# A change to a kernel

A Trainium2 kernel in raw Bass. Each change is traced through the code before it is run; then its result is given, and at the end why.

## The inputs

From the reference program:

~~~python
D_MODEL = 1024
BATCH = 1
SEQ = 256
DEPTH = 2
GRID_W = 64
CTX_LEN = 256
N_MIXERS = 3
D_FF = 4 * D_MODEL
DEEPNORM_ALPHA = (2 * DEPTH) ** 0.25
DEEPNORM_BETA = (8 * DEPTH) ** -0.25
LN_EPS = 1e-5
RMS_EPS = 1e-6
GLA_HEADS = 4
GLA_DK = D_MODEL // 2
GLA_DV = D_MODEL
GLA_HK = GLA_DK // GLA_HEADS
GLA_HV = GLA_DV // GLA_HEADS
GLA_RANK = 16
GLA_GATE_NORM = 16.0
GLA_CHUNK = 64
GLA_IN = 2 * GLA_DK + 2 * GLA_DV + 2 * GLA_RANK
SSD_DI = 2 * D_MODEL
SSD_HEADDIM = 64
SSD_HEADS = SSD_DI // SSD_HEADDIM
SSD_GROUPS = 8
SSD_REP = SSD_HEADS // SSD_GROUPS
SSD_STATE = 128
SSD_CONV = 5
SSD_CHUNK = 64
SSD_GN = SSD_GROUPS * SSD_STATE
SSD_CONV_DIM = SSD_DI + 2 * SSD_GN
SSD_IN = SSD_DI + SSD_CONV_DIM + 2 * SSD_HEADS
HY_ORDER = 2
HY_SHORT = 3
HY_EMB = 33
HY_FW = 64
HY_DECAY_TARGET = 1e-2
HY_FAST_DECAY = 0.3
HY_SLOW_DECAY = 1.5
HY_FILTER_GAIN = 0.05
HEAD_DIM = 64
N_SLOTS = D_MODEL // HEAD_DIM
CONV_CH = D_MODEL // 2
CONV_W = 3
NA_HEADS = N_SLOTS // 2
NA_ROWS = 8
def setup_inputs(seed=0):
    out = dict(first_inputs(seed))
    for name, value in second_inputs(seed + 1).items():
        if name != "x":
            out[name + "_2"] = value
    return out
def setup_inputs(seed=0):
    import zlib
    import numpy as np
    out = dict(_drawn_inputs(seed))
    spreads = {}
    factors = {'gla_b_a2': 3.145,
     'gla_norm': 6.79,
     'ssd_conv_b': 6.527,
     'ssd_d': 5.824,
     'ssd_norm': 6.71,
     'ev_q_g_2': 8.0,
     'ev_k_g_2': 8.0,
     'ev_rpb_2': 8.0,
     'od_cq_g_2': 8.0,
     'od_ck_g_2': 8.0,
     'od_sink_2': 8.0,
     'od_dq_g_2': 8.0,
     'od_dk_g_2': 8.0,
     'od_lam_q2_2': 8.0,
     'od_lam_k2_2': 8.0,
     'od_subln_g_2': 4.792}
    for name, (base, spread) in spreads.items():
        noise = np.random.default_rng([zlib.crc32(name.encode()), seed]).standard_normal(out[name].shape)
        drawn = base * np.exp(spread * noise) if base else spread * noise
        out[name] = jnp.asarray(drawn.astype(out[name].dtype))
    for name, factor in factors.items():
        out[name] = (out[name] * factor).astype(out[name].dtype)
    return out
~~~

## The kernel

This version passes the check below. Parts that the changes do not touch are left out, as marked.

~~~python
from contextlib import ExitStack
import itertools
import math
import numpy as np
import concourse.bass as bass
from concourse import mybir
F32 = mybir.dt.float32
ALU = mybir.AluOpType
ACT = mybir.ActivationFunctionType
AX = mybir.AxisListType
P = 128
EXP_LN = "natural_log_exp_and_others"
D = 1024
KD = D // P
LAT = 256
CTX = 256
TOK = LAT + CTX
# ... lines 18 to 20 left out
NBANK = 6
SLOTS = 4
SLOT = 4096
NEG = -1e30
ARENA = 23936
# ... lines 26 to 32 stand in the diff
    c[:, C_ID:C_ID + P] = np.eye(P)
    c[:, C_TRIF:C_TRIF + P] = i[:, None] <= i[None, :]
# ... lines 35 to 65 left out
class Signal:
    def __init__(self, sem):
        self.sem, self.made, self.seen = sem, 0, {}
# ... lines 69 to 71 left out
    def taken(self, who, n=1):
        self.seen[who] = self.seen.get(who, 0) + n
        return self.sem, self.seen[who]
    def passed(self, who, n=1):
        self.seen[who] = self.seen.get(who, 0) + n
class Chain:
    def __init__(self, eng, sem):
        self.eng, self.sem, self.n = eng, sem, 0
# ... lines 80 to 83 left out
    def wait(self, n=None):
        self.eng.wait_ge(self.sem, self.n if n is None else n)
class Banks:
    def __init__(self, banks, full, free):
        self.banks, self.full_sem, self.free_sem, self.base = banks, full, free, 0
        self.count = len(free)
# ... lines 90 to 96 left out
    def full(self, eng, i):
        eng.wait_ge(self.full_sem, self.base + i + 1)
        return self.banks[(self.base + i) % self.count]
    def freed(self, eng, i):
        g = self.base + i
        eng.wait_ge(self.free_sem[g % self.count], g // self.count + 1)
    def release(self, eng, i):
        eng.drain().then_inc(*self.free(i))
    def free(self, i):
        return self.free_sem[(self.base + i) % self.count], 1
class Weights:
    def __init__(self, slots, landed):
        self.slots, self.landed, self.plan, self.done = slots, landed, [], []
        self.dmas = [0] * SLOTS
    def block(self, pe, pieces, kt):
        n = len(self.plan)
        self.plan.append((pieces, kt))
        self.dmas[n % SLOTS] += len(pieces)
        pe.wait_ge(self.landed[n % SLOTS], 16 * self.dmas[n % SLOTS])
        return self.view(n)
# ... lines 117 to 120 left out
    def view(self, n):
        pieces, kt = self.plan[n]
        cols = sum(p.shape[-1] for p in pieces)
        return self.slots[n % SLOTS][:, 0:kt * cols].rearrange("p (k c) -> p k c", k=kt)
    def used(self, sem, count):
        self.done.append((sem, count))
class Ring:
    def __init__(self, landed):
        self.landed, self.dmas = landed, [0] * len(landed)
        self.plan, self.done, self.vacant, self.second_pass = [], [], {}, None
# ... lines 131 to 138 left out
    def block(self, pe, pieces, kt):
        n = len(self.plan)
        at = self.place(kt * sum(p.shape[-1] for p in pieces))
        self.plan.append((pieces, kt, at))
        self.dmas[n % len(self.landed)] += len(pieces)
        pe.wait_ge(self.landed[n % len(self.landed)], 16 * self.dmas[n % len(self.landed)])
        return self.view(n)
    def view(self, n):
        return self.plan[n][2][1].rearrange("p (k c) -> p k c", k=self.plan[n][1])
    def used(self, sem, count):
        self.done.append((sem, count))
    def overlapped(self, n):
        name, _, a, b = self.plan[n][2]
# ... lines 152 to 160 left out
def build(nc, I, out, stop=None):
    ctx = ExitStack()
    with ctx:
        def sb(name, shape):
            return ctx.enter_context(nc.sbuf_tensor(name, shape, F32))
        def sem(name):
            return ctx.enter_context(nc.semaphore(name))
# ... lines 168 to 172 left out
        arena = sb("arena", [P, ARENA])
# ... lines 174 to 180 left out
        banks_t = [ctx.enter_context(nc.psum_tensor(f"bank{i}", [P, 512], F32)) for i in range(NBANK)]
# ... lines 182 to 187 left out
        full_sem = sem("products")
        free_sem = [sem(f"bank_free{i}") for i in range(NBANK)]
        W = Weights(slots, [sem(f"weights_landed{i}") for i in range(SLOTS)])
        signals = {}
        BLOCKS = 11
        R = Ring([sem(f"rows_landed{i}") for i in range(BLOCKS)])
        def S(name):
            if name not in signals:
                signals[name] = Signal(sem(name))
            return signals[name]
# ... lines 198 to 204 left out
        rows, col = [], {}
# ... lines 206 to 229 left out
        NT = -(-NR // P)
# ... lines 231 to 277 left out
        ada_cols_bank, ada_rows_bank = banks_t[NBANK], banks_t[NBANK + 1]
# ... lines 279 to 428 left out
        even_guest = (rooms(arena_at(11264, D), arena_at(12288, D))[0:2] + rooms(arena_at(0, D))[0:1],
                      condition_rows(arena_at(21760, 2 * D), both_sides))
# ... lines 431 to 558 left out
        class Norm:
            def __init__(self, ln, m, q, T, snake, rms=False):
                self.ln, self.m, self.q, self.T, self.snake, self.rms = ln, m, q, T, snake, rms
                self.sides = 2 if T == TOK and not rms else 1
                self.products = 1 if ln is None else 2 + rms
                self.at, self.acc, self.sq = KD, n_acc, rl
            def tile(self, eng, B, k):
                B.freed(eng, k)
# ... lines 567 to 590 left out
            def dve_tile(self, dve, B, ch, k):
# ... lines 592 to 601 left out
                if k:
# ... lines 603 to 605 left out
                    dve.wait_ge(S("sq_used").sem, S("sq_used").made)
# ... lines 607 to 632 left out
            def root(self, act, ch, src, T, **kw):
                ch.wait(ch(act.activation(rstds[0][:, 0:T], src, ACT.Ln, **kw)))
                act.activation(rstds[0][:, 0:T], rstds[0][:, 0:T], ACT.Exp, scale=-0.5).then_inc(*S("root").given())
            def dve_end(self, dve, B, ch):
# ... lines 637 to 656 left out
                for k in range(KD):
# ... lines 658 to 661 left out
                    if self.sides == 2:
                        dve.wait_ge(S("normed").sem, S("normed").made)
# ... lines 664 to 668 left out
            def dve_rms(self, dve, ch, T):
                for k in range(KD):
                    dve.tensor_tensor(uT[:, k, 0:T], hT[:, k, 0:T], rstds[0][:, 0:T], ALU.mult)\
                       .then_inc(*S("normed").given())
                    if T == TOK:
                        dve.wait_ge(S("normed").sem, S("normed").made)
# ... lines 675 to 684 left out
            def act_end(self, act, B, ch):
# ... lines 686 to 695 left out
                if not self.rms:
                    self.act_modulate(act, hT)
                    act.wait_ge(S("u_lat").sem, S("u_lat").made)
# ... lines 699 to 718 left out
        def feature_major(pe, B, i, w, c0, x, kt, t0, t1, m=P, ready=None):
# ... lines 720 to 727 left out
        def first_features(pe, B, tiles, T):
            T = T if isinstance(T, tuple) else (T,) * len(tiles)
            both = max(T) == TOK
            banks = [B.empty(pe, i) for i, w, c0, m in tiles]
            for k in range(KD):
# ... lines 733 to 735 left out
                for (i, w, c0, m), bank, t in zip(tiles, banks, T):
# ... lines 737 to 739 left out
        def token_major(pe, B, i, w, c0, c1, x, kt, t):
            bank = B.empty(pe, i)
            for k in range(kt):
                ins = pe.matmul(bank[:, 0:c1 - c0], x[:, k, t * P:t * P + P], w[:, k, c0:c1], start=(k == 0),
                                stop=(k == kt - 1))
# ... lines 745 to 752 stand in the diff
                self.x, self.kt, self.m, self.q, self.T, self.snake = x, kt, m, q, T, snake
# ... lines 754 to 765 stand in the diff
                if self.norm:
                    self.norm.act_begin(act)
# ... lines 768 to 772 left out
            def dve(self, dve, B, ch):
                if self.norm:
                    self.norm.dve_begin(dve, ch)
                    self.norm.dve_ctx_sums(dve, ch)
                if self.gated:
# ... lines 778 to 783 stand in the diff
                    y = bank[:, 0:LAT]
                    if self.gated:
# ... lines 786 to 791 left out
                    elif self.snake:
# ... lines 793 to 803 left out
        class Tiles:
            def __init__(self, v):
                u, n = v.shape[1] // 2, v.shape[2] // 2
                self.u, self.n = u, n
                self.c11, self.c12 = v[:, 0:u, 0:n], v[:, 0:u, n:2 * n]
                self.c21, self.c22 = v[:, u:2 * u, 0:n], v[:, u:2 * u, n:2 * n]
                self.second = v[:, u:2 * u, :].rearrange("p u (s t) -> p u s t", s=2)
# ... lines 811 to 814 left out
        class Seven:
            ORDER = ("11", "12", "S1", "22", "S2", "S4", "S3")
            TOKENS = {"S1": 1, "22": 2, "S3": 1}
            def __init__(self, x, at, room=None):
                kt, T = x.shape[1], x.shape[2]
                h, n = kt // 2, T // 2
                room = room or h * n
                self.h, self.n = h, n
                self.x11, self.x12 = x[:, 0:h, 0:n], x[:, 0:h, n:T]
                self.x21, self.x22 = x[:, h:kt, 0:n], x[:, h:kt, n:T]
                self.t1, (self.t2, self.t3, self.t4) = self.x12, (arena_at(at + i * room, h, n) for i in range(3))
                self.right = {"11": self.x11, "12": self.x21, "S1": self.t1, "22": self.t4, "S2": self.t2, "S4": self.x22,
                              "S3": self.t3}
# ... lines 828 to 831 left out
            def token_sum(self, dve, step):
                made = S("token_sums")
                if step > 1:
                    dve.wait_ge(made.sem, made.made)
                out, a, b = {1: (self.t1, self.x12, self.x11), 2: (self.t2, self.x22, self.t1),
                             4: (self.t4, self.t2, self.x21), 3: (self.t3, self.t2, self.x11)}[step]
                dve.tensor_tensor(out, a, b, ALU.subtract).then_inc(*made.given())
# ... lines 839 to 858 left out
            def pool(pool, B, w, at):
                made = S("weight_sums")
                a11, a12, a21, a22 = Seven.blocks(w)
                c = a11.shape[2] // 2
                def halves_of(out, x, y, op):
                    pool.tensor_tensor(out[:, :, 0:c], x[:, :, 0:c], y[:, :, 0:c], op)
                    pool.tensor_tensor(out[:, :, c:2 * c], x[:, :, c:2 * c], y[:, :, c:2 * c], op)\
                        .then_inc(*made.given())
                halves_of(a21, a21, a22, ALU.add)
                B.full(pool, at("11"))
                pool.wait_ge(made.sem, made.made)
                halves_of(a11, a21, a11, ALU.subtract)
                B.full(pool, at("12"))
                pool.wait_ge(made.sem, made.made)
# ... lines 873 to 904 left out
        class Hidden(Stage):
# ... lines 906 to 918 left out
            def made(self, tiles):
                return S("hid_done").sem, self.quads_before + -(-tiles // 4)
            def pe_units(self, pe, B, columns):
                views = {}
                for i, (q, name) in enumerate(self.order):
# ... lines 924 to 930 left out
                    if name == "S3":
                        W.used(full_sem, B.base + i + 1)
# ... lines 933 to 946 left out
            def __init__(self, w1, T, guest=None, ctx=False):
                self.guest, self.ctx, self.w1 = guest, ctx, w1
                self.lay(T, 32, 8, 32 * T)
                self.products = 56 + (KD if ctx else 0)
# ... lines 951 to 990 left out
            def __init__(self, w1, w3, T, guest=None):
                self.guest = guest
                nf = w1.shape[1] // P
                self.w = (w1, w3)
                self.quad = [(c, min(4, nf - c)) for c in range(0, nf, 4)]
                self.lay(T, nf, 2 * len(self.quad), nf * T + 4 * T)
                self.other = arena_at(nf * T, 4, T)
                self.products = len(self.order)
# ... lines 999 to 1037 left out
            def __init__(self, w, src, m, q, norm, guest=None):
                self.w, self.src, self.m, self.q, self.norm, self.guest = w, src, m, q, norm, guest
                self.T, kt = src.T, src.hid.shape[1]
                cut = 2 * -(-kt // 4)
                self.chunks = [(0, cut), (cut, kt)]
                self.sevens = [Seven(src.hid[:, a:b, :], kt * self.T, cut // 2 * self.T // 2) for a, b in self.chunks]
                self.order = [(c, u, name) for c in range(2) for u in range(self.NU) for name in Seven.ORDER]
                self.index = {ev: i for i, ev in enumerate(self.order)}
                self.products = len(self.order) + norm.products
                self.blocks = []
                self.before = sum(2 * s.NU for s in down_stages)
                down_stages.append(self)
                norm.at, norm.tile = len(self.order), self.tile_done
                norm.acc = [arena_at(512 * i, TOK) for i in range(2)]
                norm.sq = [arena_at(1024 + 512 * i, TOK) for i in range(2)]
                self.out = halves[:, :, 0:self.T]
# ... lines 1054 to 1090 left out
            def add(self, dve, j, f, s, cols):
                return dve.scalar_tensor_tensor(out=hT[:, f, cols], in0=self.out[:, j, cols],
                                                scalar=self.m[:, 8 * self.q + f, s:s + 1], in1=hT[:, f, cols], op0=ALU.mult,
                                                op1=ALU.add)
# ... lines 1095 to 1166 left out
            def __init__(self, guest):
                self.guest = guest
# ... lines 1169 to 1246 left out
        class GlaScan(Stage):
# ... lines 1248 to 1251 left out
            def __init__(self):
                order = []
                for s in range(6):
                    order += [("score", s, 0), ("turn", s, 0), ("out", s, 0), ("out", s, 1), ("kv", s, 0), ("kv", s, 1)]
                    order += [("sum", s - 1, 0)] if s - 1 in self.gates else []
                order += [("score", 6, 0), ("score", 7, 0), ("out", 6, 0), ("out", 6, 1), ("out", 7, 0), ("out", 7, 1),
                          ("sum", 6, 0), ("sum", 7, 0)]
                self.order = order
                self.index = {ev: i for i, ev in enumerate(order)}
                self.products = len(order)
# ... lines 1262 to 1426 left out
            def dve(self, dve, B, ch):
                self.ends(dve, ch, 1)
                for s, (z, t, n) in enumerate(self.steps):
# ... lines 1430 to 1454 left out
                    for b in range(2 if n < 3 else 0):
                        i = self.index["kv", s, b]
                        bank = B.full(dve, i)
                        for j in range(2):
                            h = 2 * b + j
                            src = bank[:, j * 256:j * 256 + 256]
# ... lines 1461 to 1471 left out
        NG = 8
        s_z = arena_at(0, 16, LAT)
        s_y = arena_at(4096, 16, LAT)
# ... lines 1475 to 1490 left out
        s_el, s_lw = (s_tot[:, 256 * i:256 * i + 256].rearrange("p (t h) -> p t h", t=4) for i in range(2))
        s_square = [arena_at(11168 + 512 * i, 2, LAT) for i in range(2)]
# ... lines 1493 to 1503 stand in the diff
                order = [("project", 0, j) for j in range(4)] + [("dt", 0, 0), ("convolve", 0, 0), ("decay", 0, 0)]
                def order_has(kind, n):
                    return (kind, n, 0) in order
                z, gated, summed = gates(self.Z_START), 0, 0
# ... lines 1508 to 1510 left out
                for g in range(NG):
# ... lines 1512 to 1517 left out
                    order += [("silu", g, 3), ("turn", g, 2), ("turn", g, 3), ("decays", k0, 0), ("decays", k0 + 1, 0)]
                    order += [("turn", g, 0), ("turn", g, 1), ("products", k0, 0), ("products", k0 + 1, 0)]
                    order += [("state", k0, 0), ("decays", k0 + 2, 0), ("state", k0 + 1, 0), ("decays", k0 + 3, 0)]
                    order += [("sums", k0 + 4, 0), ("products", k0 + 2, 0), ("products", k0 + 3, 0), ("overlap", g, 0)]
                    order += [("sums", k0 + 5, 0), ("state", k0 + 2, 0), ("state", k0 + 3, 0)]
                    order += [("decays", k0 + 4, 0), ("decays", k0 + 5, 0)]
                    if g == NG - 1:
                        z = gates(self.Z_LAST)
                    for n in range(4, 8):
# ... lines 1527 to 1538 stand in the diff
                            order += [("gate", gated, 0)]
                            gated += 1
                        if n in (5, 7) and order_has("gate", summed):
                            order += [("total", summed, 0)]
# ... lines 1543 to 1548 stand in the diff
                    kind, k, _ = ev
                    count = dict(project=1, dt=1, cum=2, z=1, turn=1, overlap=1, sums=1).get(kind, 0)
                    if kind == "products":
# ... lines 1552 to 1557 left out
            def tile(self, g, j):
                return [2 * g, 2 * g + 1, 16 + g, 24 + g][j]
# ... lines 1560 to 1564 left out
            def pe(self, pe, B):
                w_in = I["ssd_w_in"][0]
                w = None
                for ev in self.order:
                    kind, k, j = ev
                    i = self.index.get(ev)
                    if kind == "project":
# ... lines 1572 to 1579 left out
                        if j == 3:
                            W.used(full_sem, B.base + i + 1)
                    if kind == "dt":
# ... lines 1583 to 1589 left out
                        W.used(full_sem, B.base + i + 1)
                    if kind == "z":
                        w_z = W.block(pe, [w_in[:, k * P:k * P + P]], KD)
                        feature_major(pe, B, i, w_z, 0, uT, KD, 0, LAT)
                        W.used(full_sem, B.base + i + 1)
# ... lines 1595 to 1626 left out
                    if kind == "products":
# ... lines 1628 to 1641 left out
                            i += 1
                        if n < 6:
# ... lines 1644 to 1649 stand in the diff
                            ins = pe.matmul(ada_cols_bank[:, 0:LAT], one, s_square[k % 2][:, f, :], start=(k == f == 0),
                                            stop=(k == NG - 1 and f == 1))
                        ins.then_inc(*S("gate_summed").given())
            def act(self, act, B, ch):
                ch.wait(ch(act.activation(alog[:, :], alog[:, :], ACT.Exp)))
                for ev in self.order:
# ... lines 1656 to 1698 left out
                    if kind == "gate":
# ... lines 1700 to 1706 left out
                        act.wait_ge(S("squares").sem, S("squares").made)
                        for f in (2 * k, 2 * k + 1):
                            act.activation(s_y[:, f, :], s_y[:, f, :], ACT.Copy, scale=vc("ssd_norm", f))\
                               .then_inc(*S("gated").given())
                act.wait_ge(*S("gate_summed").taken("act", 2))
                ch.wait(ch(act.activation(s_root, ada_cols_bank[:, 0:LAT], ACT.Ln, scale=1.0 / 2048, bias=eps_col[RMS_EPS])))
# ... lines 1713 to 1819 left out
        m_y = arena_at(0, KD, TOK)
# ... lines 1821 to 1846 left out
        class EvenProject(Stage):
            joined = True
            FLIPS = [(raw, first, heads, c) for raw, first, heads in m_braw for c in range(0, heads * 384, 512)]
            def __init__(self, guest):
                self.guest = guest
                order = [("q", j) for j in range(4)]
                for j in range(4):
                    order += [("k", j), ("sum", j)]
                for j in range(4):
                    order += [("b", j), ("sum", 4 + j)]
                for j in range(4):
                    order += [("c", j), ("flip", 2 * j), ("flip", 2 * j + 1)]
                order += [("u", j) for j in range(4)] + [("v", j) for j in range(4)]
                order = [ev for ev in order if ev[0] != "flip" or ev[1] < len(self.FLIPS)]
                self.order, self.index = order, {ev: i for i, ev in enumerate(order)}
                self.products = len(order)
            def head(self, n):
                return (m_q if n < 4 else m_k)[:, n % 4, :], "ev_q_g_2" if n < 4 else "ev_k_g_2"
            def pe(self, pe, B):
                S("rstd_used").passed("pe", 8)
                w_in, first = I["ev_w_in_2"][0], dict(b=0, c=512, u=1024, q=1536, k=2048, v=2560)
                for i, (kind, j) in enumerate(self.order):
# ... lines 1869 to 1877 left out
                    elif kind == "flip":
                        raw, _, heads, c = self.FLIPS[j]
                        if j == 0:
                            pe.wait_ge(S("moe_loads").sem, 16 * 16)
                        src = raw.rearrange("p h m c -> p (h m c)")[:, c:min(c + 512, heads * 384)]
# ... lines 1883 to 1887 left out
                    if kind in first and j == 3:
                        W.used(full_sem, B.base + i + 1)
            def act(self, act, B, ch):
                t = I["ev_rpb_2"]
                for b in range(2):
                    for raw, first, heads in m_braw:
                        for h in range(heads):
                            src = bass.AP(tensor=t.tensor, offset=(first + h) * 15 * 31 + (5 - b) * 31 + 15 - 63,
                                          ap=[[1, GRID], [31, 6], [1, GRID]])
                            act.dma_start(raw[64 * b:64 * b + 64, h, :, :], src).then_inc(S("moe_loads").sem, 16)
# ... lines 1898 to 1913 left out
            def dve(self, dve, B, ch):
                dve_link(ch, dve.memset(arena[:, 15872:15872 + 8 * (LAT + 2)], 0.0))
                for i, (kind, j) in enumerate(self.order):
# ... lines 1917 to 1919 left out
                    if kind in "qk":
                        x, _ = self.head(j if kind == "q" else 4 + j)
                        dve.tensor_copy(x, B.full(dve, i)[:, :]).then_inc(*S("head").given())
                        B.release(dve, i)
                    if kind == "sum":
                        x, gain = self.head(j)
# ... lines 1926 to 1936 left out
                    if kind == "u":
# ... lines 1938 to 1949 left out
                        dve_link(ch, dve.tensor_tensor(m_y[:, j, :], m_y[:, j, :], m_g[:, j, :], ALU.mult))
                    if kind == "v" and j % 2 == 0:
                        bank = B.full(dve, i)
                        dve.tensor_copy(m_v[:, j, 0:512], bank[:, :]).then_inc(*B.free(i))
        LAM_INIT = 0.8 - 0.6 * math.exp(-0.3)
# ... lines 1955 to 1975 stand in the diff
            def scored(self, n):
                if n >= len(self.items):
                    return []
                return [n] if not self.paired(n) else [] if n % 2 else [n, n + 1]
            def pair_pe(self, pe, B, n):
                its = self.items[n:n + 2]
                banks = [B.empty(pe, self.order["s", n + a, 0]) for a in range(2)]
# ... lines 1983 to 1990 left out
                for it, bank in zip(its, banks):
# ... lines 1992 to 1995 left out
            def stats(self, n, j):
                o = 12 * (n % 4) + 6 * j
# ... lines 1998 to 2003 stand in the diff
                        if n % 2 == 0:
                            self.pair_pe(pe, B, n)
                    elif kind == "s":
                        q, k = it["maps"][j]
                        pe.matmul(B.empty(pe, i)[:, 0:nk], q, k, start=True, stop=True).then_inc(full_sem, 1)
                    elif kind == "t":
# ... lines 2010 to 2016 left out
                    elif kind == "o":
                        B.freed(pe, self.order["t", n, 0])
                        bank = B.empty(pe, i)
                        w = it["v"][0].shape[1]
                        for t, v in enumerate(it["v"]):
                            ins = pe.matmul(bank[:, 0:w], m_pt[n % 2][:, t * P:t * P + P], v, start=(t == 0),
# ... lines 2023 to 2029 stand in the diff
                        for t, x in enumerate(src):
                            ins = pe.transpose(bank[:, t * P:t * P + P], x, ident)
                        ins.then_inc(full_sem, 1)
            def act(self, act, B, ch):
                N = len(self.items)
                for n in range(-self.ahead, N + 1):
# ... lines 2036 to 2061 left out
            def dve(self, dve, B, ch):
                N, (pr, before) = len(self.items), S("pr").taken("dve", 0)
                for n in range(-self.ahead, N + 2):
                    if n + self.ahead < N:
# ... lines 2066 to 2076 left out
                        if len(it["maps"]) == 2:
                            (den, _, rc, eps), (den1, _, rc1, _) = (self.stats(n + self.ahead, j)[2:6] for j in range(2))
                            s0, s1 = (self.score(n + self.ahead, j) for j in range(2))
                            dve.wait_ge(pr, before + self.maps[n + self.ahead])
# ... lines 2081 to 2085 left out
                    if 0 <= n - 1 < N:
# ... lines 2087 to 2095 left out
                                dve_link(ch, dve.tensor_tensor(den, den, es, ALU.add))
                            dve_link(ch, dve.reciprocal(rc, den))
# ... lines 2098 to 2104 stand in the diff
                            ins = dve.tensor_copy(dst, bank[:, 0:P * len(src)])
                        else:
                            ins = dve.tensor_scalar(dst, bank[:, 0:P * len(src)], gain, None, ALU.mult)
                        ins.then_inc(*B.free(i))
                S("pr").passed("dve", self.maps[-1])
        def even_attention():
            rows = m_o.rearrange("p (t c) -> p t c", t=4)
            items, turns = [], {}
            for f, t in itertools.product(range(4), range(4)):
                for h in (2 * f, 2 * f + 1):
                    r, lat = 64 * (h % 2), t < 2
                    ks = 0 if lat else LAT
                    items.append(dict(
                        maps=[(m_q[r:r + 64, f, t * P:t * P + P], m_k[r:r + 64, f, ks:TOK])], nk=TOK - ks, sink=None,
                        bias=m_bias[:, h, 2 - 2 * t:6 - 2 * t, :].rearrange("p m c -> p (m c)") if lat else None,
                        v=[m_v[:, j, h * 64:h * 64 + 64] for j in range(ks // P, 4)], sub=False,
# ... lines 2121 to 2127 stand in the diff
            items, turns, window, diff = [], {}, {}, {}
            for f, t in itertools.product(range(4), range(2)):
                for h in (2 * f, 2 * f + 1):
                    r = 64 * (h % 2)
                    window[h, t] = len(items)
                    items.append(dict(
                        maps=[(m_ql[r:r + 64, f, t * P:t * P + P], m_k[r:r + 64, h // 4, :])], nk=TOK, sink=h,
                        bias=late_const(C_SWA + t * LAT, LAT), sub=False,
                        v=[m_v[:, j, 64 * (h // 4):64 * (h // 4) + 64] for j in range(4)],
# ... lines 2137 to 2143 stand in the diff
                    maps=[(m_ql[64 * i:64 * i + 64, 4 + d, t * P:t * P + P], m_k[64 * i:64 * i + 64, 2 + d, :])
                          for i in range(2)], nk=TOK, sink=None, bias=None, sub=True,
# ... lines 2146 to 2152 stand in the diff
            def __init__(self):
                tiles = [("cq", j) for j in range(4)] + [("dq", j) for j in range(4)] + [("ck", 0)]
                tiles += [("cv", j) for j in range(4)] + [("dk", j) for j in range(4)] + [("dv", j) for j in range(4)]
                heads = [tile for tile in tiles if tile[0] in ("cq", "dq", "ck", "dk")]
                self.heads, order, sums, turns = heads, [], 0, 0
                for i, tile in enumerate(tiles):
                    order.append(tile)
                    if i >= 4 and sums < len(heads) and tiles.index(heads[sums]) < i:
# ... lines 2161 to 2185 left out
            def pe(self, pe, B):
                first = dict(cq=0, dq=512, ck=1024, dk=1280, dv=1792)
                for kind, j in self.order:
# ... lines 2189 to 2224 left out
                    if (kind, j) in (("cq", 3), ("dq", 3), ("cv", 3), ("dk", 3), ("dv", 3)):
                        W.used(full_sem, B.base + i + 1)
            def act(self, act, B, ch):
# ... lines 2228 to 2230 left out
                for kind, j in self.order:
# ... lines 2232 to 2234 left out
                    if kind == "square":
                        x, _, T = self.head(j)
# ... lines 2237 to 2244 left out
            def dve(self, dve, B, ch):
# ... lines 2246 to 2250 left out
                for kind, j in self.order:
                    i = self.index.get((kind, j))
                    if (kind, j) in self.heads:
                        x, _, T = self.head(self.heads.index((kind, j)))
# ... lines 2255 to 2290 left out
        class Router(Stage):
# ... lines 2292 to 2294 left out
            def pe(self, pe, B):
# ... lines 2296 to 2301 left out
                W.used(full_sem, B.base + self.LOGITS + 1)
# ... lines 2303 to 2407 left out
            def __init__(self, name, at, first, last):
                self.name, self.at, self.first, self.last = name, at, first, last
                self.shape = (P, I[name].shape[3])
# ... lines 2411 to 2415 left out
        class Experts(Stage):
            def __init__(self, n):
                self.n = n
                self.groups = [4] * NE if n else FIRST_GROUPS
                self.first = [32 * sum(self.groups[:at]) for at in range(NE + 1)]
                every = self.first[NE]
                self.joined = n == 0
                self.x = arena_at(5120 if n else 18304, KD, every)
                self.sel = arena_at(18304 if n else 2048, 2, every)
                self.selg = arena_at(20352 if n else 2048 + 2 * every, 2, every)
                order = [("gather", half_, k) for half_ in range(2) for k in range(KD)] + [("slots", 0, i) for i in range(4)]
                for e in range(NE):
                    order += [("hidden", e, i) for i in range(2 * self.groups[e])]
                    if e:
                        order += [("scatter", e - 1, i) for i in range(4)]
                    order += [("output", e, i) for i in range(self.groups[e])]
                order += [("scatter", NE - 1, i) for i in range(4)]
                self.order = order
                self.index = {ev: i for i, ev in enumerate(order)}
                self.products = len(order)
# ... lines 2436 to 2480 left out
            def output_pe(self, pe, B, e):
# ... lines 2482 to 2484 left out
                for a, b in QCUTS:
# ... lines 2486 to 2493 left out
                    if b < QT:
                        ins.then_inc(*used.given())
                        R.used(used.sem, used.made)
                    else:
                        R.used(B.full_sem, B.base + self.index["output", e, self.groups[e] - 1] + 1)
# ... lines 2499 to 2509 left out
            def pe(self, pe, B):
# ... lines 2511 to 2516 left out
                if self.n == 0:
                    R.vacant["arena"] = [(B.full_sem, B.base + self.index["slots", 0, 3] + 1)]
# ... lines 2519 to 2533 left out
            def act(self, act, B, ch):
                self.gather_act(act, B, 0)
                self.gather_act(act, B, 1)
                if self.n:
                    act.wait_ge(*S("hid_turned").taken("act", FIRST_GROUPS[-1]))
# ... lines 2539 to 2612 left out
        class Store(Stage):
            products = 4
# ... lines 2615 to 2632 left out
        M = mods
# ... lines 2634 to 2640 left out
        ada01, ada10, ada11 = six(0, 1, (0, 1)), six(1, 0, range(6)), six(1, 1, (0, 1))
        even_places = [3, 3] + [4] + [p + d for p in (6, 8, 10, 12, 14, 16, 18, 20, 23, 26) for d in (0, 1)] + [28]
        stages = [Start(), Modulate()]
        stages += [GlaProject(AdaGuest(six(0, 0, range(6))[2:], early, early_guest)), GlaScan(),
                   Residual(I["gla_w_out"][0], y8, KD, M[0], 2, TOK, True, norm=Norm(0, M[0], 3, TOK, False),
                            ready=lambda pe, k: k % 4 == 0 and pe.wait_ge(S("gla_y").sem, 7 + k // 4))]
        hid = HiddenRelu2(I["ffn_w1"][0], TOK, AdaGuest(ada01[0:4], spread(5, 52, 32), hidden_guest))
# ... lines 2648 to 2669 stand in the diff
        stages += [Experts(n) for n in range(2)]
        if stop is not None:
            stages, loop_at = stages[:mark[stop]], None
        STAGE_NAMES[:] = [type(s).__name__ for s in stages] + ["Store"]
# ... lines 2674 to 2676 left out
        block = ctx.enter_context(nc.Block())
# ... lines 2678 to 2684 left out
        def run(name, eng, ch):
            B, own = Banks(banks_t, full_sem, free_sem), Banks(banks_t, expert_full, expert_free)
            barriers = [0]
            def stage(n, st):
# ... lines 2689 to 2694 left out
                banks = own if isinstance(st, Experts) else B
# ... lines 2696 to 2710 left out
        def _(pe):
            run("pe", pe, None)
        @block.scalar
        def _(act):
            run("act", act, Chain(act, chain_sem["act"]))
        @block.vector
        def _(dve):
            run("dve", dve, Chain(dve, chain_sem["dve"]))
        @block.gpsimd
        def _(pool):
# ... lines 2721 to 2730 left out
        def _(sync):
            def stream():
                for n, (pieces, kt) in enumerate(W.plan):
                    if n >= SLOTS:
                        sync.wait_ge(*W.done[n - SLOTS])
                    v = W.view(n)
                    at = 0
                    for piece in pieces:
                        c = piece.shape[-1]
                        sync.dma_start(v[:, :, at:at + c], piece.rearrange("(k p) c -> p k c", p=P))\
                            .then_inc(W.landed[n % SLOTS], 16)
                        at += c
            def stream_experts(blocks):
                sync.wait_ge(S("ranked").sem, 1)
                chosen = {}
                for n in blocks:
                    pieces, kt, _ = R.plan[n]
# ... lines 2748 to 2750 left out
                    for piece in pieces:
                        if piece.at not in chosen:
                            chosen[piece.at] = sync.value_load(experts_at[0:1, piece.at:piece.at + 1], min_val=0, max_val=NE - 1)
                        src, c = piece.source(chosen[piece.at]), piece.shape[-1]
                        sync.dma_start(v[0:src.shape[0], :, at:at + c], src).then_inc(R.landed[n % BLOCKS], 16)
# ... lines 2756 to 2787 left out
~~~

## The check

Each version is built for the chip and then run in the instruction-level simulator with its race detector on. The run must end, and the outputs must be finite and agree with the reference within bounds. A version can fail by a data race, a semaphore race, a deadlock, NaN or inf, wrong values, a read of memory that it has not written, or a refusal by the build. The simulator fills memory that was never written with NaN and refuses most reads of bytes that still belong to an earlier tile.

## Change 1, to the kernel above

~~~diff
--- before.py
+++ after.py
@@ -26,7 +26,7 @@
 C_ID, C_TRIF, C_TRIB, C_ONE, C_HALF, C_COL, C_FLIP, C_IOTA, C_RANK, C_CAP = 0, 128, 256, 384, 512, 640, 704, 832, 960, 968
 C_KEPT = 976
 C_ROT, C_DUP, C_SWA, C_COS, C_SIN, C_END = 976, 1104, 1360, 1872, 2128, 2384
-RANKS, FIRST_GROUPS = (0, 4, 2, 5, 1, 6, 3, 7), (4, 2, 3, 2, 4, 2, 3, 2)
+RANKS, FIRST_GROUPS = (4, 0, 5, 2, 6, 1, 7, 3), (2, 4, 2, 3, 2, 4, 1, 3)
 def constants():
     c = np.zeros((P, C_END), np.float32)
     i = np.arange(P)
@@ -745,8 +745,8 @@
             ins.then_inc(full_sem, 1)
         class Residual(Stage):
             products = KD
-            def __init__(self, w, x, kt, m, q, T, snake, norm=None, gated=False, ready=None):
-                self.norm, self.gated = norm, gated
+            def __init__(self, w, x, kt, m, q, T, snake, norm=None, gated=False, ready=None, begun=None):
+                self.norm, self.gated, self.begun = norm, gated, begun
                 self.ready = ready or (lambda pe, k: pe.wait_ge(*S("gated").taken("pe")))
                 self.joined = gated or ready is not None
                 self.products = KD + (norm.products if norm else 0)
@@ -754,12 +754,19 @@
                 self.per = min(4, SLOT // (kt * P))
                 self.w = w
             def pe(self, pe, B):
+                begun = 0
+                if self.begun:
+                    if self.gated:
+                        pe.wait_ge(*S("gated").taken("pe", 2))
+                    self.begun.finish(pe, B)
+                    begun = self.begun.n
                 for c in range(0, KD, self.per):
-                    w = W.block(pe, [self.w[:, c * P:(c + self.per) * P]], self.kt)
-                    for j in range(self.per):
+                    w = W.block(pe, [self.w[:, c * P:(c + self.per) * P]], self.kt) if c or not begun else self.begun.block
+                    for j in range(max(begun - c, 0), self.per):
                         ready = self.ready if self.joined and c == j == 0 else None
                         feature_major(pe, B, c + j, w, j * P, self.x, self.kt, 0, self.T, ready=ready)
-                    W.used(full_sem, B.base + c + self.per)
+                    if max(begun - c, 0) < self.per:
+                        W.used(full_sem, B.base + c + self.per)
                 if self.norm:
                     self.norm.pe(pe, B)
             def act(self, act, B, ch):
@@ -778,6 +785,8 @@
                     dve.wait_ge(*S("root").taken("dve"))
                 for k in range(KD):
                     bank = B.full(dve, k)
+                    if self.begun and k < self.begun.n:
+                        bank = self.begun.tile(k)
                     def add(h, y, s):
                         return dve.scalar_tensor_tensor(out=h, in0=y, scalar=self.m[:, 8 * self.q + k, s:s + 1], in1=h,
                                                         op0=ALU.mult, op1=ALU.add)
@@ -1493,11 +1502,33 @@
         s_add = [arena_at(12192 + LAT * i, LAT) for i in range(2)]
         s_t1, s_t2 = (halves[:, 1, 256 * i:256 * i + 256].rearrange("p (t h) -> p t h", t=4) for i in range(2))
         s_root = rstds[1][:, 0:LAT]
+        class Begun:
+            def __init__(self, w, x, kt, n, per, banks, each):
+                self.w, self.x, self.kt, self.n, self.per, self.banks, self.each = w, x, kt, n, per, banks, each
+                self.T, self.k = x.shape[2], [0] * n
+            def tile(self, j):
+                return self.banks[j // self.each][:, j % self.each * self.T:j % self.each * self.T + self.T]
+            def add(self, pe, tiles, k1):
+                if not any(self.k):
+                    self.block = W.block(pe, [self.w[:, 0:self.per * P]], self.kt)
+                for j in tiles:
+                    for k in range(self.k[j], k1):
+                        ins = pe.matmul(self.tile(j), self.block[:, k, j * P:j * P + P], self.x[:, k, :],
+                                        start=(j % self.each == k == 0),
+                                        stop=(j % self.each == self.each - 1 and k == self.kt - 1))
+                    self.k[j] = k1
+                return ins
+            def finish(self, pe, B):
+                for b in range(0, self.n, self.each):
+                    self.add(pe, range(b, b + self.each), self.kt).then_inc(full_sem, self.each)
+                if self.n == self.per:
+                    W.used(full_sem, B.base + self.n)
         class Ssd(Stage):
             joined = True
             steps = [(0, 2), (1, 3), (0, 3), (1, 2), (0, 0), (1, 1), (0, 1), (1, 0)]
             Z_START, Z_TURN, Z_LAST = 2, (2, 2, 2, 2, 2, 2, 0, 2), 0
-            def __init__(self):
+            def __init__(self, begun):
+                self.begun = begun
                 zs = iter(range(16))
                 def gates(n):
                     return [next(zs) for _ in range(n)]
@@ -1527,12 +1558,16 @@
                         k = k0 + n
                         if g + 1 < NG:
                             order += [("project", g + 1, n - 4)]
+                        elif n == 4:
+                            order += [("begin", 0, 0)]
                         elif n - 4 < len(z):
                             order += [("z", z[n - 4], 0)]
                         order += [("products", k, 0)]
                         if n > 4 and g + 1 < NG:
                             order += [("convolve", g + 1, n - 5)]
                         order += [("state", k, 0)]
+                        if (g, n) == (NG - 1, 5):
+                            order += [("begin", 1, 0)]
                         if n < 6:
                             order += [("spread", k + 2, 0), ("sums", k + 2, 0), ("decays", k + 2, 0)]
                         if n in (4, 6) and gated < g and ("zsilu", 2 * gated + 1, 0) in order:
@@ -1543,6 +1578,7 @@
                             summed += 1
                 order += [("zsilu", i, 0) for i in z]
                 for n in range(summed, NG):
+                    order += [("begin", 2, 0)] * (n == NG - 1)
                     order += [("gate", n, 0)] * (n >= gated) + [("total", n, 0)]
                 self.order, self.index, i = order, {}, 0
                 for ev in order:
@@ -1644,6 +1680,11 @@
                             bank = B.empty(pe, i)
                             pe.matmul(bank[:, 0:256], s_xb[:, g % 2, t * 384 + 256:t * 384 + 384], s_xw[k % 2][:, :, :],
                                       start=True, stop=True).then_inc(full_sem, 1)
+                    if kind == "begin":
+                        tiles, k1 = (((0,), 12), ((1,), 12), ((0, 1), 14))[k]
+                        if k != 1:
+                            pe.wait_ge(*S("gated").taken("pe", k1 if k == 0 else 2))
+                        self.begun.add(pe, tiles, k1)
                     if kind == "total":
                         pe.wait_ge(*S("squares").taken("pe"))
                         for f in range(2):
@@ -1955,21 +1996,35 @@
         lam_t = small[:, 60:61]
         sub_gain = small[:, 61:62]
         class Attention(Stage):
-            def __init__(self, items, turns, ahead):
+            def __init__(self, items, turns, ahead, begun, fill):
+                self.begun, self.fill = begun, fill
                 self.items, self.turns, self.ahead = items, turns, ahead
                 self.maps = list(itertools.accumulate(len(it["maps"]) for it in items))
                 N, order = len(items), []
                 for n in range(-ahead, N + 2):
                     for m in self.scored(n + ahead):
                         order += [("s", m, j) for j in range(len(items[m]["maps"]))]
+                    if n in fill:
+                        order += [("begin", n, 0)]
                     if 0 <= n < N:
                         order += [("t", n, 0)]
                     if 0 <= n - 1 < N:
                         order += [("o", n - 1, 0)]
                     if n - 2 in turns:
                         order += [("f", n - 2, 0)]
-                self.order = {key: i for i, key in enumerate(order)}
-                self.products = len(order)
+                self.order, i = {}, 0
+                for key in order:
+                    self.order[key] = i
+                    i += key[0] != "begin"
+                self.products = i
+            def fill_pe(self, pe, B, n):
+                tiles, k1 = self.fill[n]
+                for m in sorted(self.turns):
+                    if min(self.begun.k[j] for j in tiles) <= self.turned_tile(m) < k1:
+                        B.freed(pe, self.order["f", m, 0])
+                self.begun.add(pe, tiles, k1)
+            def turned_tile(self, m):
+                return self.turns[m][4]
             def paired(self, n):
                 first = n - n % 2
                 return all(len(it["maps"]) == 1 for it in self.items[first:first + 2])
@@ -1998,6 +2053,9 @@
                 return [small[:, o + x:o + x + 1] for x in range(6)]
             def pe(self, pe, B):
                 for (kind, n, j), i in self.order.items():
+                    if kind == "begin":
+                        self.fill_pe(pe, B, n)
+                        continue
                     it = self.items[n]
                     nk = it["nk"]
                     if kind == "s" and self.paired(n):
@@ -2023,7 +2081,7 @@
                                             stop=(t == len(it["v"]) - 1))
                         ins.then_inc(full_sem, 1)
                     else:
-                        dst, src, gain, made = self.turns[n]
+                        dst, src, gain, made, _ = self.turns[n]
                         for m in made:
                             B.freed(pe, self.order["o", m, 0])
                         bank = B.empty(pe, i)
@@ -2098,7 +2156,7 @@
                         bank = B.full(dve, i)
                         dve.tensor_scalar(it["o"], bank[:, 0:w], rc, None, ALU.mult).then_inc(*B.free(i))
                     if n - 2 in self.turns:
-                        dst, src, gain, made = self.turns[n - 2]
+                        dst, src, gain, made, _ = self.turns[n - 2]
                         i = self.order["f", n - 2, 0]
                         bank = B.full(dve, i)
                         if gain is None:
@@ -2121,7 +2179,7 @@
                         o=rows[:, t, h * 64:h * 64 + 64]))
                 if t == 3:
                     n = len(items)
-                    turns[n - 1] = (m_y[:, 4 + f, :], [rows[:, t, f * P:f * P + P] for t in range(4)], None, range(n - 8, n))
+                    turns[n - 1] = (m_y[:, 4 + f, :], [rows[:, t, f * P:f * P + P] for t in range(4)], None, range(n - 8, n), 4 + f)
             return items, turns
         def odd_attention():
             rows = m_o.rearrange("p (t c) -> p t c", t=2)
@@ -2137,7 +2195,7 @@
                         o=rows[:, t, h * 64:h * 64 + 64]))
                 if t:
                     turns[len(items) - 1] = (m_y[:, f, 0:LAT], [rows[:, t, f * P:f * P + P] for t in range(2)], None,
-                                             [window[x, t] for x in (h - 1, h) for t in range(2)])
+                                             [window[x, t] for x in (h - 1, h) for t in range(2)], f)
             for d, t in itertools.product(range(4), range(2)):
                 diff[d, t] = len(items)
                 items.append(dict(
@@ -2146,7 +2204,7 @@
                     v=[m_v[:, j, P + d * P:P + d * P + P] for j in range(4)], o=rows[:, t, 512 + d * P:512 + d * P + P]))
                 if t:
                     turns[len(items) - 1] = (m_y[:, 4 + d, 0:LAT], [rows[:, t, 512 + d * P:512 + d * P + P] for t in range(2)],
-                                             sub_gain, [diff[d, t] for t in range(2)])
+                                             sub_gain, [diff[d, t] for t in range(2)], 4 + d)
             return items, turns
         class OddProject(Stage):
             joined = True
@@ -2648,22 +2706,32 @@
         stages += [hid, Down(I["ffn_w2"][0], hid, M[0], 5, Norm(8, M[1], 0, TOK, True),
                              AdaGuest(ada01[4:6] + ada10[0:2], spread(4, 50, 32), down_guest))]
         mark = {"b1l0": len(stages)}
-        stages += [Ssd(), Residual(I["ssd_w_out"][0], s_y, 16, M[1], 2, LAT, True, norm=Norm(16, M[1], 3, LAT, False),
-                                   gated=True)]
+        pair_banks = [ada_cols_bank, ada_rows_bank]
+        begun = Begun(I["ssd_w_out"][0], s_y, 16, 2, 2, [ada_rows_bank], 2)
+        even_begun = Begun(I["ev_w_out_2"][0], m_y, KD, 2, 4, pair_banks, 1)
+        odd_begun = Begun(I["od_w_out_2"][0], m_y[:, :, 0:LAT], KD, 4, 4, pair_banks, 2)
+        even_fill = {2 * i + 2: ((i // 4,), i % 4 + 1) for i in range(8)}
+        even_fill.update({18 + 2 * i: ((i % 2,), 5 + i // 2) for i in range(6)})
+        odd_fill = {16: ((0, 1), 3), 17: ((2, 3), 3), 18: ((0, 1), 4), 19: ((2, 3), 4), 20: ((0, 1), 5), 21: ((2, 3), 5),
+                    22: ((0, 1), 6), 23: ((2, 3), 6), 24: (range(4), 7)}
+        stages += [Ssd(begun), Residual(I["ssd_w_out"][0], s_y, 16, M[1], 2, LAT, True, norm=Norm(16, M[1], 3, LAT, False),
+                                        gated=True, begun=begun)]
         mark["b1l1m"] = len(stages)
         hid = HiddenRelu2(I["ffn_w1"][1], LAT, ctx=True)
         stages += [hid, Down(I["ffn_w2"][1], hid, M[1], 5, Norm(24, M[2], 0, LAT, False, True))]
         mark["b1"] = len(stages)
-        stages += [EvenProject(AdaGuest(ada10[2:5], even_places, even_guest)), Attention(*even_attention(), 2),
-                   Residual(I["ev_w_out_2"][0], m_y, KD, M[2], 2, TOK, False, norm=Norm(None, M[2], 3, TOK, False))]
+        stages += [EvenProject(AdaGuest(ada10[2:5], even_places, even_guest)), Attention(*even_attention(), 2, even_begun, even_fill),
+                   Residual(I["ev_w_out_2"][0], m_y, KD, M[2], 2, TOK, False, norm=Norm(None, M[2], 3, TOK, False),
+                            begun=even_begun)]
         mark["b2l0m"] = len(stages)
         hid = HiddenSwiglu(I["ffn_w1_2"][0], I["ffn_w3_2"][0], TOK,
                            AdaGuest(ada10[5:6] + ada11[0:5], spread(5, 78, 48), late_guest))
         stages += [hid, Down(I["ffn_w2_2"][0], hid, M[2], 5, Norm(None, M[3], 0, TOK, False),
                              AdaGuest(ada11[5:6], spread(5, 48, 8), down_guest))]
         mark["b2l0"] = len(stages)
-        stages += [OddProject(), Attention(*odd_attention(), 2),
-                   Residual(I["od_w_out_2"][0], m_y, KD, M[3], 2, LAT, False, norm=Norm(None, M[3], 3, LAT, False))]
+        stages += [OddProject(), Attention(*odd_attention(), 2, odd_begun, odd_fill),
+                   Residual(I["od_w_out_2"][0], m_y, KD, M[3], 2, LAT, False, norm=Norm(None, M[3], 3, LAT, False),
+                            begun=odd_begun)]
         mark["b2l1m"] = len(stages)
         stages += [Router()]
         loop_at = len(stages) + 1
~~~

### Trace

1. Hunks in order.
- `RANKS, FIRST_GROUPS`: new expert order; group sum 22 becomes 21.
- `Residual`: takes `begun`, finishes its tiles on PE, skips them in the loop, and DVE reads them from `begun.tile(k)`.
- `Begun`: new class; partial sums in `ada_cols_bank`/`ada_rows_bank`, one weight block, `full_sem`.
- `Ssd`: "begin" events 0, 1, 2, with waits on `gated`.
- `Attention`: "begin" events, `self.order`, `self.products`, `fill_pe`; turns gain a fifth field.
- Stage list: three `Begun` objects and two fill tables.

2. Groups. By rank, the old tuple gave ranks 0..7 groups 4,4,3,3,2,2,2,2. The new one gives 4,4,3,3,2,2,2,1, so only rank 7 shrinks, to 32 slots. `every` goes from 704 to 672. `self.x` at 18304 ended at 18304 + 8·704 = 23936 = `ARENA`; now it ends at 23680. Does the last expert's count reach anything fixed? `FIRST_GROUPS[-1]` goes from 2 to 3 and is read by name in `taken("act", FIRST_GROUPS[-1])`. Expert 6 has 2 hidden and 1 output products, and the order list builds from `self.groups`. Overflow goes to the second pass of 4 groups each. The gather's split in two halves is in omitted lines: the old boundary 352 was both half of 704 and the end of expert 3; the new expert boundary is still 352, but half of 672 is 336. This cannot be settled on the printed code.

3. Accumulate flags, the sharpest PSUM rule. The Trainium skill (PSUM) says a first matmul clears the written bits of the whole bank over its quadrants, and later unflagged writes overwrite where bits are clear. `start=(j % self.each == k == 0)` means j % each == 0 and k == 0.
- Ssd: each = 2, T = 256, one bank. "begin" 0 runs tile 0 with k 0..11, start at k = 0. "begin" 1 runs tile 1, k 0..11, unflagged: its columns 256..511 have clear bits, so k = 0 overwrites and the rest adds.
- Even: each = 1, T = 512, tile 0 in cols, tile 1 in rows; each starts its own bank.
- Odd: tiles 0, 1 in cols and 2, 3 in rows; at n = 16 tile 0 starts before tile 1, and at n = 17 tile 2 before tile 3.
No second start hits an open bank.

4. Do the k ranges cover every product once? Ssd: 12, 14, then `finish` to 16. Even: tile 0 reaches 1..4 at n = 2,4,6,8, tile 1 at 10,12,14,16; then 5,5,6,6,7,7 at 18..28; `finish` adds k = 7. Odd: 3,4,5,6 in pairs at 16..23, 7 at n = 24, and `finish` adds k = 7. N is 32 and 24, so all fill keys lie within `range(-2, N + 2)`. `ins` is always bound, since every call advances.

5. `gated` counts. Each gate gives two. In Ssd the gates at n = 4 need `gated < g`: gate 0 at g = 1, up to gate 5 at g = 6, given z units (2 at start, 2 per turn). At g = 7, n = 4 "begin" 0 is listed before gate 6 and takes 12: gates 0..5. Does ACT need later PE work for gate 5? Its squares buffer 1 last served total 3, listed earlier, so no cycle. Gate 6 follows; total 6 at n = 5; the final loop has n = 7 only, so "begin" 2 takes 2 more (14, gate 6), then gate 7 and total 7. `finish` takes the last 2: 16 in all, matching 16 chunks of `s_y`. `s_y` is final after the ACT Copy that signals `gated`; "begin" 1 reuses chunks already awaited.

6. `Z_LAST` is 0, so the `elif n == 4` displaces no z event. `count.get(kind, 0)` gives "begin" no product slot. "total" uses `ada_cols_bank`; the Ssd partial sum uses only `ada_rows_bank`, so its flagged matmuls do not disturb the gate sum. Any use of `ada_rows_bank` inside omitted Ssd lines is not visible.

7. Weight bookkeeping. `W.done` must follow plan order. Ssd per = 2, n = 2: `finish` registers `B.base + 2`, the loop at c = 0 has an empty j range and skips `W.used`; c = 2 takes a new block. Even: per = 4, n = 2: `finish` skips, j = 2, 3 run with `begun.block`, `W.used` at base + 4. Odd: n = per = 4, `finish` registers base + 4. No other block falls between begin and finish on the printed lines, as Attention takes none and no z follows. Even block: 8·512 = 4096 = `SLOT`; Ssd: 16·256 = 4096.

8. `full_sem` and free counts. `finish` increments by `each` on the last matmul; matmuls complete in program order, per the Trainium skill (TensorE), so one increment covers both tiles of a bank. An increment of 2 is unusual: the skill's overview speaks of 1 for compute. Waits at base + 1 and base + 2 are both satisfied by the jump; a refusal is not evident.
PE no longer calls `B.empty` for begun tiles, while DVE still frees them. Can that free overtake the free six products back? Even: the last six products are t30, o29, t31, o30, o31, f31; t30 was awaited by PE before o30, and o29 is freed by DVE itself. Odd: o21, t23, o22, f21; t23 is awaited before o23 and the others are DVE's own. Ssd: ACT's frees precede its last `gated`, as far as printed. Tile 6's `empty` still waits for tile 0's free. Counts hold.

9. Attention dependencies. `fill_pe` waits on the "f" product whose tile lies in [k, k1). Even n = 18 needs tile 4: turn 7, "f" at n = 9. n = 22 needs turn 15 at 17; n = 26 needs turn 23, "f" at n = 25, just issued. DVE frees f23 in its iteration 25, needing o24 and scores up to 27, all issued before, so no cycle. Odd: n = 16 needs turns 3, 7, 11 (n = 5, 9, 13); n = 18 needs 15 at 17; 20 needs 17 at 19; 22 needs 19 at 21; 24 needs 21 at 23. The free is on DVE's copy into `m_y`, so the read follows the write.

10. Even `m_y` tiles 0..3 are written by EvenProject's DVE and read without a wait from n = 2. `Attention` shows no `joined = True`, unlike its neighbours, so a stage barrier should order them; the barrier code is left out. The non-joined even and odd `Residual` rely on the same for chunk 7. `self.order` keeps product indices by not counting "begin", and the PE loop skips `self.items[n]` for it. Both unpackings of `self.turns` take five fields, and all three assignments to `turns` supply them.

11. Bank reuse. DVE reads tile 0 of even in cols while PE finishes tile 1 in rows: different banks. Odd finishes cols fully before its increment. Ssd likewise. The residual's later tiles use the six ring banks. Guests return to the ada banks after the residual's norm, which needs DVE's pass over all tiles.

12. Weighing: no printed line yields a fault. The riskiest access is the unflagged start of the second tile in a shared bank, closed by `start=(j % self.each == k == 0)` with the first tile always issued first; next the early reads of turned `m_y` tiles, closed by `B.freed(pe, self.order["f", m, 0])`. Residual doubt lies in the one-group expert and its gather halves, and in earlier users of the ada banks. Forecast: it passes.

Verdict before the run: it passes the check (chance of passing: 75 in 100).

### Result

The version passed the check. It also gave the right result on a Trainium2 chip.

## Why change 1 passed

A near version failed with a data race:

~~~text
RaceCondition: Single-core race (core 0)
WRITE(arena) without proper synchronization with prior op READ(arena) which is PE instruction #5554, but this WRITE is only synchronized with PE instructions through #5548.
Prior Instruction I-7442 :  PE Matmult out=[dt.float32@bank_pair_set+512:[[1024, 128], [1, 256]]] in=[dt.float32@arena_set+1536:[[23936, 128], [1, 256]], dt.float32@slot_set+14080:[[16384, 128], [1, 128]]] start_tensor_calc=False stop_tensor_calc=False tile_size=(128, 128) tile_position=(0, 0) 
[cut]
~~~

From that version to this one:

~~~diff
--- before.py
+++ after.py
@@ -2020,7 +2020,7 @@
             def fill_pe(self, pe, B, n):
                 tiles, k1 = self.fill[n]
-                if k1 > 4:
-                    turn = sorted(m for m in self.turns if self.turned_tile(m) == k1 - 1)[0]
-                    B.freed(pe, self.order["f", turn, 0])
+                for m in sorted(self.turns):
+                    if min(self.begun.k[j] for j in tiles) <= self.turned_tile(m) < k1:
+                        B.freed(pe, self.order["f", m, 0])
                 self.begun.add(pe, tiles, k1)
             def turned_tile(self, m):
@@ -2713,5 +2713,5 @@
         even_fill = {2 * i + 2: ((i // 4,), i % 4 + 1) for i in range(8)}
         even_fill.update({18 + 2 * i: ((i % 2,), 5 + i // 2) for i in range(6)})
-        odd_fill = {16: ((0,), 4), 17: ((1,), 4), 18: ((2,), 4), 19: ((3,), 4), 20: ((0, 1), 5), 21: ((2, 3), 5),
+        odd_fill = {16: ((0, 1), 3), 17: ((2, 3), 3), 18: ((0, 1), 4), 19: ((2, 3), 4), 20: ((0, 1), 5), 21: ((2, 3), 5),
                     22: ((0, 1), 6), 23: ((2, 3), 6), 24: (range(4), 7)}
         stages += [Ssd(begun), Residual(I["ssd_w_out"][0], s_y, 16, M[1], 2, LAT, True, norm=Norm(16, M[1], 3, LAT, False),
~~~

The easiest place to break is odd attention. From n = 16 PE sums `m_y` tiles that DVE's turn copies are still writing, in the same stage. Item m's turn is product "f" at n = m + 2: tile 3 is turn 15, at n = 17.

The near version waited only `if k1 > 4`, yet its table read tiles 0 to 3 (`k1` = 4) at n = 16 to 19. The message's read decodes so: arena 1536 = 3·512 is tile 3; slot offset 14080 − 12288 = 1792 = 3·512 + 2·128 is k = 3, j = 2; the bank-pair offset 512 is the second bank. That is `18: ((2,), 4)`. The write is likely DVE's copy for turn 15, synchronized only through that turn's transposes. If only matmuls and transposes are numbered, 5548 plus two score matmuls plus k = 0 to 3 gives 5554.

The passing loop calls `B.freed(pe, self.order["f", m, 0])` for every turned tile in [min k, k1). The new table reads tile 3 first at n = 18, after "f" is issued; the old table under the new wait would have PE at n = 16 wait for its own n = 17 product (not run).

The rule, from message and code: a read of what another engine writes needs a wait that covers that write, here the one on DVE's copy.

The trace in hindsight. Step 9 decided it: "The free is on DVE's copy into `m_y`, so the read follows the write", with the odd turns 3, 7, 11 at n = 5, 9, 13 and turn 15 at 17, all of which recount. No step that the forecast rests on proved false; step 5's "2 per turn" overlooks the 0 for turn 6 in `Z_TURN`, which moves none of the gates it counts, since 14 units are out after turn 5.

Step 2's gather halves (336 against 352), step 6's other users of `ada_rows_bank` and step 10's barrier rested on left-out lines. The pass shows that none of them broke this run, and the increment of 2 in step 8 was accepted, on the chip too.

To carry over. When partial sums are moved into the stage that still produces their operand, list for each early read the producing turn, its issue step and the wait on its consumer's copy; the wait must cover every chunk read and name a product already issued.
